# A change to a kernel

A Trainium2 kernel in Tile for eight cores. Each change is traced through the code before it is run; then its result is given, and at the end why.

## The inputs

From the reference program:

~~~python
D_MODEL = 1024
BATCH = 1
SEQ = 1024
DEPTH = 1
D_MIX = D_MODEL
D_ATTN = D_MIX // 2
D_POOL = D_MIX - D_ATTN
N_DIFF_HEADS = 4
DIFF_QK_DIM = D_ATTN // (2 * N_DIFF_HEADS)
DIFF_V_DIM = 2 * DIFF_QK_DIM
POOL_WINDOWS = (2, 4, 8, 16)
N_POOL_GROUPS = len(POOL_WINDOWS)
POOL_GROUP_DIM = D_POOL // N_POOL_GROUPS
D_IN_PROJ = 3 * D_ATTN + D_POOL
N_EXPERTS = 32
TOP_K = 4
D_FF = D_MODEL
SWIGLU_LIMIT = 7.0
SWIGLU_ALPHA = 1.702
Q_BLOCK = 128
MOE_BLOCK = 128
RMS_EPS = 1e-5
kernel_name = "hymba_style_diffattn_pool_moe_block"
_drawn_inputs = setup_float32
def setup_float32(seed: int = 0) -> dict:
    key = jax.random.key(0)
    ks = jax.random.split(key, 24)
    f32 = jnp.float32
    L = DEPTH
    def nrm(k, shape, scale):
        return jax.random.normal(k, shape, f32) * scale
    return {
        "x": nrm(ks[0], (BATCH, SEQ, D_MODEL), 1.0),
        "norm1_g": 1.0 + nrm(ks[1], (L, D_MODEL), 0.02),
        "w_in": nrm(ks[2], (L, D_MODEL, D_IN_PROJ), D_MODEL ** -0.5),
        "lambda_q1": nrm(ks[3], (L, DIFF_QK_DIM), 0.1),
        "lambda_k1": nrm(ks[4], (L, DIFF_QK_DIM), 0.1),
        "lambda_q2": nrm(ks[5], (L, DIFF_QK_DIM), 0.1),
        "lambda_k2": nrm(ks[6], (L, DIFF_QK_DIM), 0.1),
        "subln_g": 1.0 + nrm(ks[7], (L, DIFF_V_DIM), 0.02),
        "w_pool": nrm(ks[8], (L, N_POOL_GROUPS, POOL_GROUP_DIM, POOL_GROUP_DIM), POOL_GROUP_DIM ** -0.5),
        "b_pool": nrm(ks[9], (L, N_POOL_GROUPS, POOL_GROUP_DIM), 0.01),
        "pool_scale": 1.0 + nrm(ks[10], (L, D_POOL), 0.02),
        "w_out": nrm(ks[11], (L, D_MIX, D_MODEL), D_MIX ** -0.5),
        "norm2_g": 1.0 + nrm(ks[12], (L, D_MODEL), 0.02),
        "router_w": nrm(ks[13], (L, D_MODEL, N_EXPERTS), D_MODEL ** -0.5),
        "router_b": nrm(ks[14], (L, N_EXPERTS), 0.01),
        "w_gate": nrm(ks[15], (L, N_EXPERTS, D_MODEL, D_FF), D_MODEL ** -0.5),
        "b_gate": nrm(ks[16], (L, N_EXPERTS, D_FF), 0.01),
        "w_up": nrm(ks[17], (L, N_EXPERTS, D_MODEL, D_FF), D_MODEL ** -0.5),
        "b_up": nrm(ks[18], (L, N_EXPERTS, D_FF), 0.01),
        "w_down": nrm(ks[19], (L, N_EXPERTS, D_FF, D_MODEL), D_FF ** -0.5),
        "b_down": nrm(ks[20], (L, N_EXPERTS, D_MODEL), 0.01),
        "final_g": 1.0 + nrm(ks[21], (D_MODEL,), 0.02),
    }
def setup_float32(seed=0):
    import zlib
    import numpy as np
    out = dict(_drawn_inputs(seed))
    spreads = {}
    factors = {'lambda_q2': 34.365,
     'b_gate': 8.0,
     'b_up': 22.425,
     'b_down': 8.0,
     'final_g': 7.554,
     'b_pool': 2.893}
    for name, (base, spread) in spreads.items():
        noise = np.random.default_rng([zlib.crc32(name.encode()), seed]).standard_normal(out[name].shape)
        drawn = base * np.exp(spread * noise) if base else spread * noise
        out[name] = __import__('jax').numpy.asarray(drawn.astype(out[name].dtype))
    for name, factor in factors.items():
        out[name] = (out[name] * factor).astype(out[name].dtype)
    return out
def setup_inputs():
    return {k: jnp.asarray(v).astype(jnp.bfloat16) for k, v in setup_float32(0).items()}
~~~

## The kernel

This version passes the check below. Parts that the changes do not touch are left out, as marked.

~~~python
import contextlib
import ml_dtypes
import numpy as np
import concourse.bass as bass
from concourse import mybir
from concourse.kernels.custom_comms.operand import get_peer_info
from concourse.libnrt import PhysicalAddress
BF = mybir.dt.bfloat16
F32 = mybir.dt.float32
HF = mybir.dt.float16
I32 = mybir.dt.int32
ALU = mybir.AluOpType
ACTF = mybir.ActivationFunctionType
AX = mybir.AxisListType
GROUPS = [list(range(8))]
ENGS = [mybir.EngineType.PE, mybir.EngineType.DVE, mybir.EngineType.Activation, mybir.EngineType.SP,
        mybir.EngineType.Pool]
CAP = 256
TRASH = 1024
NEG = -1.0e30
def input_shard_spec():
    four = ("core_a", "core_b")
    return {
        "w_pool": (None, four, None, None),
        "b_pool": (None, four, None),
        "pool_scale": (None, four),
    }
C_ME, C_TRI, C_ONE, C_IOTA, C_PB = 0, 128, 256, 384, 640
N_COMMON = C_PB + 8 * 4 * 5
D_MO, D_M, D_OH = 0, 128, 896
D_TIE, D_ID = D_OH + 8, D_OH + 32
N_CORE = D_ID + 18
# ... lines 33 to 63 left out
def kernel(tc, ins, outs):
# ... lines 65 to 70 left out
    hbuf = nc.dram_tensor("hbuf", [1024 + 256, 1024], BF)
    hcopy = nc.dram_tensor("hcopy", [1024, 1024], BF)
    es = contextlib.ExitStack()
    with es:
# ... lines 75 to 79 left out
        def after(inst, first):
            tc.add_manual_dep(inst.ins, first.ins.name,
                              mybir.DependencyInfo(mybir.DependencyClass.Sync, mybir.DependencyReason.DATA),
                              reason="bulk loads stay behind the exchanges")
        rows = pa.tile([128, 128], BF, name="rows")
        nc.vector.memset(rows[:], 0.0)
        nc.sync.dma_start(rows[0:8, :], ins["norm1_g"][0].rearrange("(k p) -> k p", p=128))
        identt = cst.tile([128, 128], BF, name="identt")
        nc.scalar.dma_start(identt[:], t_ident[:, :])
        ident = identt[:]
        identh_ = cst.tile([128, 128], HF, name="identh_")
        nc.vector.tensor_copy(identh_[:], ident)
        identh = identh_[:]
        X = pa.tile([128, 8, 1024], BF, name="X", tag="X")
        W = pa.tile([128, 8, 4, 128], BF, name="W")
# ... lines 95 to 99 left out
        def load_x(e):
            for j in range(4):
                (nc.sync if j % 2 == 0 else nc.scalar).dma_start(X[:, e * 4 + j, :], xv[e, :, j, :])
        def load_wi(f):
            nc.sync.dma_start(W[:, :, f, :], wv[bass.ds(head, 1), :, :, f, :].rearrange("o p k c -> (o p) k c"))
# ... lines 105 to 109 left out
        def row(r, n, src):
            nc.gpsimd.dma_start(rows[r:r + n, :], src)
# ... lines 112 to 115 left out
        brows = pa.tile([128, 2, 128], BF, name="brows")
# ... lines 117 to 120 left out
        core = cst.tile([128, N_CORE], BF, name="core")
        nc.sync.dma_start(core[:], t_core[bass.ds(pid * 128, 128), :])
        common = cst.tile([128, N_COMMON], BF, name="common")
        nc.sync.dma_start(common[:], t_common[:, :])
        ones = common[:, C_ONE:C_ONE + 128]
        lamt = cst.tile([128, 4, 64], BF, name="lamt")
        for n, key in enumerate(("lambda_q1", "lambda_k1", "lambda_q2", "lambda_k2")):
            nc.gpsimd.dma_start(lamt[:, n, :], ins[key][:, :].to_broadcast([128, 64]))
        wpool = cst.tile([128, 128], BF, name="wpool")
        nc.gpsimd.dma_start(wpool[:], ins["w_pool"][0, 0])
        xo = mid.tile([128, 1024], BF, name="xo")
# ... lines 132 to 134 left out
        g2b = mid.tile([128, 1024], BF, name="g2b")
        nc.sync.dma_start(g2b[:], ins["norm2_g"][:, :].to_broadcast([128, 1024]))
        rw = mid.tile([128, 8, 32], BF, name="rw")
        nc.sync.dma_start(rw[:], ins["router_w"][0].rearrange("(k p) e -> p k e", p=128))
        rbb = mid.tile([128, 32], BF, name="rbb")
        nc.sync.dma_start(rbb[:], ins["router_b"][:, :].to_broadcast([128, 32]))
        wout = wp.tile([128, 8, 1024], BF, name="wout", tag="R", bufs=1)
# ... lines 142 to 144 left out
        zero = cst.tile([128, 512], BF, name="zero")
        nc.gpsimd.memset(zero[:], 0.0)
        wts, dyn = {}, {}
        def plan():
            for e in range(4):
# ... lines 150 to 155 left out
                for kind, q in [(kind, q) for q in range(4) for kind in "gu"] + [("d", q) for q in range(4)]:
                    cq = slice(q * 256, q * 256 + 256)
                    if (e, kind) == (1, "d"):
                        whole = whole or wp.tile([128, 8, 1024], BF, name="wd1", tag="R", bufs=1)
                        t = whole[:, :, cq]
                    else:
                        t = wp.tile([128, 8, 256], BF, name=f"w{kind}{e}{q}", tag="w")[:]
# ... lines 163 to 167 left out
        loader = plan()
        def pieces(n, gate=None):
            for _ in range(n):
                d = next(loader, None)
                if d is not None and gate is not None:
                    after(d, gate)
# ... lines 174 to 176 left out
        def big(shape, dt, name):
            return ps.tile(shape, dt, name=name, tag="big", bufs=2)
        def one(shape, dt, name):
            return ps.tile(shape, dt, name=name, tag="one", bufs=3)
        mhalf = cst.tile([128, 8], F32, name="mhalf")
        nc.gpsimd.memset(mhalf[:], -0.5)
        def rsqrt(dst, src, n, inv, scale=1.0):
            t = cst.tile([128, 8], F32, name="rs_t", bufs=3)
            nc.vector.tensor_scalar(t[:, :n], src, inv * scale, 1e-5 * scale, ALU.mult, ALU.add)
            nc.gpsimd.tensor_tensor(dst, t[:, :n], mhalf[:, :n], ALU.pow)
        gp = one([128, 8], BF, "gp")
        nc.tensor.transpose(gp[:], rows[0:8, :], ident[0:8, 0:8])
        g1 = cst.tile([128, 8], F32, name="g1")
        nc.vector.tensor_scalar(g1[:], gp[:], 1 / 16, None, ALU.mult)
        def junk():
            return pa.tile([128, 1024], BF, name="junk", tag="Em", bufs=4)
        ss = pa.tile([128, 8], F32, name="ss")
        rstd = pa.tile([128, 8], F32, name="rstd")
        hT = pa.tile([128, 2, 8, 512], HF, name="hT")
# ... lines 196 to 215 left out
        KVU = pa.tile([128, 8, 384], HF, name="KVU")
        kT = pa.tile([128, 2, 512], HF, name="kT")
        q0 = pa.tile([128, 512], HF, name="q0")
        q1 = pa.tile([128, 512], HF, name="q1")
# ... lines 220 to 245 left out
        rq = pa.tile([128, 4], F32, name="rq")
        nc.vector.tensor_scalar(rq[:], rstd[:, bass.ds(par * 4, 4)], 0.125, None, ALU.mult)
        nrq = pa.tile([128, 4], F32, name="nrq")
        nc.vector.tensor_scalar(nrq[:], rq[:], -1.0, None, ALU.mult)
        lt = cst.tile([128, 2, 64], F32, name="lt")
        nc.gpsimd.tensor_tensor(lt[:, 0], lamt[:, 0], lamt[:, 1], ALU.mult)
        nc.gpsimd.tensor_tensor(lt[:, 1], lamt[:, 2], lamt[:, 3], ALU.mult)
        ls = cst.tile([128, 2], F32, name="ls")
        nc.vector.tensor_reduce(ls[:], lt[:], AX.X, ALU.add)
        le = cst.tile([128, 2], F32, name="le")
        nc.scalar.activation(le[:], ls[:], ACTF.Exp)
        nlam = cst.tile([128, 1], F32, name="nlam")
        nc.vector.scalar_tensor_tensor(nlam[:], le[:, 1:2], -0.2, le[:, 0:1], ALU.add, ALU.subtract)
        SA = pa.tile([128, 8, 64], HF, name="SA")
        SP = pa.tile([128, 8, 64], HF, name="SP")
        so = pa.tile([128, 4], F32, name="so")
        ro = pa.tile([128, 4], F32, name="ro")
        def projvu(e):
            for j2 in range(2):
                vp = one([128, 2, 256], F32, "vp")
                for jj in range(2):
                    j = 2 * j2 + jj
                    n = e * 4 + j
                    for k in range(8):
                        nc.tensor.matmul(vp[:, jj, :], hT[:, e, k, j * 128:(j + 1) * 128], W[:, k, 2:4, :],
                                         start=k == 0, stop=k == 7)
                    nc.scalar.activation(KVU[:, n, 128:384], vp[:, jj, :], ACTF.Copy, scale=rstd[:, n:n + 1])
        st = {}
        O = ps.tile([128, 4, 128], F32, name="O")
        def scores(i):
            n = (i + 1) * 128
            qs = slice(i * 128, n)
            mx = pa.tile([128, 2], F32, name="mx", bufs=3)
            nb = pa.tile([128, 2], F32, name="nb", bufs=3)
            sm = pa.tile([128, 2], F32, name="sm", bufs=4)
            r = pa.tile([128, 2], F32, name="r", bufs=4)
            if i < 2:
                both = big([128, 2, 2, 256], F32, "S")
                Ss = [both[:, 0], both[:, 1]]
            else:
                Ss = [big([128, 2, 512], F32, "S")[:] for _ in range(2)]
            Es = []
            for m, qm in enumerate((q0, q1)):
                S = Ss[m]
                for e, mask in enumerate((common[:, C_ME:C_ME + 128], core[:, D_MO:D_MO + 128])):
                    nc.tensor.matmul(S[:, e, 0:n], qm[:, qs], kT[:, e, 0:n], start=True, stop=False)
                    nc.tensor.matmul(S[:, e, qs], ident, mask, start=False, stop=True)
                if i >= 2:
                    nc.vector.tensor_reduce(mx[:, m:m + 1], S[:, :, 0:n], AX.XY, ALU.max)
                    nc.vector.tensor_scalar(nb[:, m:m + 1], mx[:, m:m + 1], nrq[:, i:i + 1], None, ALU.mult)
            if i < 2:
                nc.vector.tensor_reduce(mx[:], both[:, :, :, 0:n], AX.XY, ALU.max)
                nc.vector.tensor_scalar(nb[:], mx[:], nrq[:, i:i + 1], None, ALU.mult)
            for m in range(2):
                Em = pa.tile([128, 2, 512], HF, name="Em", tag="Em", bufs=4)
                ex_ = nc.scalar.activation(Em[:, :, 0:n], Ss[m][:, :, 0:n], ACTF.Exp, bias=nb[:, m:m + 1],
                                           scale=rq[:, i:i + 1], accum_out=sm[:, m:m + 1])
                Es.append(Em)
            nc.vector.reciprocal(r[:], sm[:])
            rr = pa.tile([128, 1], F32, name="rr", bufs=4)
            nc.vector.scalar_tensor_tensor(rr[:], r[:, 1:2], sm[:, 0:1], nlam[:], ALU.mult, ALU.mult)
            D = pa.tile([128, 128], HF, name="D", bufs=3)
            nc.vector.tensor_scalar(D[:], ident, rr[:], None, ALU.mult)
            st[i] = (Es[0], Es[1], D, r[:, 0:1])
            return ex_
        def av(i):
            n = (i + 1) * 128
            E0, E1, D, r0 = st[i]
            ATs = pa.tile([128, 2, 512], HF, name="ATs", bufs=2)
            for e in range(2):
                AT = one([128, 512], F32, "AT")
                for j in range(i + 1):
                    js = slice(j * 128, (j + 1) * 128)
                    nc.tensor.matmul(AT[:, js], E0[:, e, js], ident, start=True, stop=False)
                    nc.tensor.matmul(AT[:, js], E1[:, e, js], D[:], start=False, stop=True)
                (nc.scalar.copy if e else nc.vector.tensor_copy)(ATs[:, e, 0:n], AT[:, 0:n])
            for e in range(2):
                for j in range(i + 1):
                    nc.tensor.matmul(O[:, i, :], ATs[:, e, j * 128:(j + 1) * 128], KVU[:, e * 4 + j, 128:256],
                                     start=e == 0 and j == 0, stop=e == 1 and j == i)
            nc.scalar.activation(jo[:], O[:, i, :], ACTF.Square, scale=r0, accum_out=so[:, i:i + 1])
        jo = pa.tile([128, 128], BF, name="jo")
        def subln(lo, hi):
            rsqrt(ro[:, lo:hi], so[:, lo:hi], hi - lo, 1 / 128)
            OT = one([128, 4, 128], HF, "OT")
            for i in range(lo, hi):
                On = pa.tile([128, 128], HF, name="On", bufs=3)
                nc.vector.tensor_scalar(On[:], O[:, i, :], ro[:, i:i + 1], st[i][3], ALU.mult, ALU.mult)
                nc.tensor.transpose(OT[:, i, :], On[:], identh)
            return nc.scalar.mul(SA[:, 2 * lo:2 * hi, :], OT[:, lo:hi, :].rearrange("p i (d c) -> p (i d) c", d=2), sg[:])
        def pooling():
            zp = one([128, 4, 128], F32, "zp")
            for i in range(4):
                mm = [(j, c) for j, c in ((i, 4 if i == 0 else 0), (4 + i, 5 if i == 0 else 1))]
                if i:
                    mm += [(i - 1, 2), (3 + i, 3)]
                for t, (j, c) in enumerate(mm):
                    nc.tensor.matmul(zp[:, i, :], KVU[:, j, 256:384], core[:, D_M + c * 128:D_M + (c + 1) * 128],
                                     start=t == 0, stop=t == len(mm) - 1)
            zs = pa.tile([128, 512], HF, name="zs")
            nc.vector.tensor_copy(zs[:], zp[:].rearrange("p a b -> p (a b)"))
            yp = one([128, 512], F32, "yp")
            nc.tensor.matmul(yp[:], wpool[:], zs[:], start=True, stop=True)
            nc.scalar.activation(SP[:], yp[:].rearrange("p (d c) -> p d c", d=8), ACTF.Identity,
                                 bias=pbs[:], scale=psc)
        RB = mid.tile([128, 2, 8, 64], HF, name="RB")
        scores(3)
        projvu(0)
        scores(2)
        projvu(1)
        cp = one([128, 128], BF, "cp")
        nc.tensor.transpose(cp[:], rows[:], ident)
        cols = cst.tile([128, 128], F32, name="cols")
        nc.vector.tensor_copy(cols[:], cp[:])
        bp2 = one([128, 2, 128], BF, "bp2")
        for a in range(2):
            nc.tensor.transpose(bp2[:, a, :], brows[:, a, :], ident)
        cand = cst.tile([128, 2, 128], BF, name="cand")
        nc.scalar.copy(cand[:], bp2[:])
        sg = cst.tile([128, 1], F32, name="sg")
        nc.gpsimd.tensor_scalar_mul(sg[:], cols[:, R_SG:R_SG + 1], 0.8)
        psc = cols[:, R_PS:R_PS + 1]
        pbs = cst.tile([128, 1], F32, name="pbs")
        nc.gpsimd.tensor_tensor(pbs[:], psc, cols[:, R_BP:R_BP + 1], ALU.mult)
        av(3)
        scores(1)
        gate = scores(0)
        av(2)
        pooling()
        pieces(3, gate)
        av(1)
        av(0)
        subln(2, 4)
        sa = subln(0, 2)
        with tc.collective(replica_groups=GROUPS, shared_outs=[RB[:]], sems=2) as cc:
            inc_p = cc.remote_dma_broadcast_einops(RB[:, 1], SP[:], remote_sem=cc.sems[0],
                                                   rearrange="R p S c -> S p R c")
            inc_a = cc.remote_dma_broadcast_einops(RB[:, 0], SA[:], remote_sem=cc.sems[1],
                                                   rearrange="R p S c -> S p R c")
            cc.wait_inc(cc.sems[0], inc_p, acquire=[RB[:, 1]])
            op = big([128, 1024], F32, "op")
            for f in (4, 5, 6, 7):
                for half in range(2):
                    hs = slice(half * 512, half * 512 + 512)
                    c = f % 4
                    nc.tensor.matmul(op[:, hs], RB[:, 1, 2 * c:2 * c + 2, :].rearrange("p r c -> p (r c)"),
                                     wout[:, f, hs], start=f == 4, stop=False)
            cc.wait_inc(cc.sems[1], inc_a, acquire=[RB[:, 0]])
        pieces(5, sa)
        identf = cst.tile([128, 128], F32, name="identf")
        nc.gpsimd.tensor_copy(identf[:], ident)
        rwg = mid.tile([128, 8, 32], F32, name="rwg")
        nc.gpsimd.tensor_tensor(rwg[:], rw[:], cols[:, R_G2:R_G2 + 8].unsqueeze(2).to_broadcast([128, 8, 32]), ALU.mult)
        x1 = mid.tile([128, 1024], F32, name="x1")
        s2 = mid.tile([128, 2], F32, name="s2")
        xx = pa.tile([128, 2, 1024], F32, name="xx", tag="X")
        x1T, xg1 = xx[:, 0].rearrange("p (k c) -> p k c", k=8), xx[:, 1]
        for half in range(2):
            hs = slice(half * 512, half * 512 + 512)
            for c in range(4):
                nc.tensor.matmul(op[:, hs], RB[:, 0, 2 * c:2 * c + 2, :].rearrange("p r c -> p (r c)"),
                                 wout[:, c, hs], start=False, stop=c == 3)
        for half in range(2):
            hs = slice(half * 512, half * 512 + 512)
            nc.vector.tensor_tensor(x1[:, hs], op[:, hs], xo[:, hs], ALU.add)
            nc.scalar.activation(junk()[:, hs], x1[:, hs], ACTF.Square, scale=1 / 32, accum_out=s2[:, half:half + 1])
        t2 = mid.tile([128, 1], F32, name="t2")
        nc.vector.tensor_scalar(t2[:], s2[:, 0:1], s2[:, 1:2], 1e-5, ALU.add, ALU.add)
        r2 = mid.tile([128, 1], F32, name="r2")
# ... lines 415 to 422 left out
        h2 = mid.tile([128, 1024], BF, name="h2")
        nc.vector.tensor_scalar(h2[:, 0:512], xg1[:, 0:512], r2[:], None, ALU.mult)
        nc.scalar.activation(h2[:, 512:1024], xg1[:, 512:1024], ACTF.Copy, scale=r2[:])
        Gall = mid.tile([128, 8, 32], F32, name="Gall")
        with tc.collective(replica_groups=GROUPS, shared_outs=[hbuf[0:1024, :], Gall[:]], sems=2) as cc:
            inc_h = cc.remote_dma_broadcast_einops(hbuf[0:1024, 0:512], h2[:, 0:512], remote_sem=cc.sems[0],
                                                   repeat="R p n -> S (R p) n")
            lp = one([128, 32], F32, "lp")
            for k in range(8):
                nc.tensor.matmul(lp[:], x1T[:, k, :], rwg[:, k, :], start=k == 0, stop=k == 7)
            lg = mid.tile([128, 32], F32, name="lg")
            nc.vector.scalar_tensor_tensor(lg[:], lp[:], r2[:], rbb[:], ALU.mult, ALU.add)
            v8 = mid.tile([128, 8], F32, name="v8")
            nc.vector.max(v8[:], lg[:])
            nv = mid.tile([128, 1], F32, name="nv")
            nc.vector.tensor_scalar(nv[:], v8[:, 0:1], -1.0, None, ALU.mult)
            ex = mid.tile([128, 32], F32, name="ex")
            exi = nc.scalar.activation(ex[:], lg[:], ACTF.Exp, bias=nv[:])
            nc.vector.tensor_copy(v8[:, 4:8], v8[:, 0:1].to_broadcast([128, 4]))
            rest = mid.tile([128, 32], F32, name="rest")
            nc.vector.match_replace(rest[:], v8[:], lg[:], -3.0e38)
            G = mid.tile([128, 32], F32, name="G")
            nc.vector.tensor_tensor(G[:], rest[:], lg[:], ALU.not_equal)
            er = mid.tile([128, 1], F32, name="er")
# ... lines 447 to 449 left out
            with tc.issue_after(exi.ins):
                nc.scalar.activation(nv[:], nv[:], ACTF.Silu)
            inc_g = cc.remote_dma_broadcast_einops(Gall[:], G[:], remote_sem=cc.sems[1],
                                                   repeat="R p e -> S p R e")
            inc_h += cc.remote_dma_broadcast_einops(hbuf[0:1024, 512:1024], h2[:, 512:1024], remote_sem=cc.sems[0],
                                                    repeat="R p n -> S (R p) n")
            cc.wait_inc(cc.sems[1], inc_g, acquire=[Gall[:]])
            cc.wait_inc(cc.sems[0], inc_h, acquire=[hbuf[0:1024, :]])
        ps_cm.__exit__(None, None, None)
        pa_cm.__exit__(None, None, None)
        mo = es.enter_context(tc.sbuf_pool(name="mo", bufs=1))
        pm = es.enter_context(tc.psum_pool(name="pm", bufs=1))
        Gl = mo.tile([128, 8, 4], F32, name="Gl")
        got = nc.vector.tensor_copy(Gl[:, :, 0:2], Gall[:, :, bass.ds(pid * 4, 2)])
        pieces(2, got)
        fgb = mo.tile([128, 1024], BF, name="fgb")
        nc.sync.dma_start(fgb[:], ins["final_g"][:].unsqueeze(0).to_broadcast([128, 1024]))
        bdn = mo.tile([128, 1024], BF, name="bdn")
        nc.gpsimd.memset(bdn[:], 0.0)
        nc.sync.dma_start(bdn[0:32, :], ins["b_down"][0])
        mask = mo.tile([128, 8, 4], BF, name="mask")
        maskall = mo.tile([128, 8, 32], BF, name="maskall")
        R5 = mo.tile([128, 8, 4, 5], BF, name="R5")
        nc.gpsimd.tensor_copy(R5[:].rearrange("p a b c -> p (a b c)"), common[:, C_PB:C_PB + 160])
        posm = mo.tile([128, 4, 8], F32, name="posm")
        left = mo.tile([128, 4], I32, name="left")
        words = mo.tile([128, 2], I32, name="words")
        cts = mo.tile([128, 4], F32, name="cts")
        def tables(lo):
            sl = slice(lo, lo + 2)
            nc.vector.tensor_scalar(mask[:, :, sl], Gl[:, :, sl], 0.0, None, ALU.is_gt)
            pp = pm.tile([128, 8, 2], F32, name="pp", tag="s", bufs=1)
            nc.tensor.matmul(pp[:], common[:, C_TRI:C_TRI + 128], mask[:, :, sl], start=True, stop=False)
            for b in range(7):
                nc.tensor.matmul(pp[:, b + 1:8, :], ones, mask[:, b:b + 1, sl].to_broadcast([128, 7 - b, 2]),
                                 start=False, stop=b == 6)
            nc.vector.tensor_tensor(posm[:, sl, :], pp[:].rearrange("p b s -> p s b"),
                                    mask[:, :, sl].rearrange("p b s -> p s b"), ALU.mult)
            nc.vector.tensor_copy(R5[:, :, sl, 3], Gl[:, :, sl])
            nc.vector.tensor_tensor(R5[:, :, sl, 4], Gl[:, :, sl], R5[:, :, sl, 3], ALU.subtract)
        def width_word(lo, flag):
            wf = mo.tile([128, 2], F32, name="wf", bufs=2)
            nc.vector.tensor_scalar(wf[:], cts[:, lo:lo + 2], 32.0, float(CAP), ALU.max, ALU.min)
            wd = mo.tile([128, 1], F32, name="wd", bufs=2)
            nc.vector.scalar_tensor_tensor(wd[:], wf[:, 1:2], 256.0, wf[:, 0:1], ALU.mult, ALU.add)
            if flag is None:
                nc.vector.tensor_scalar(words[:, lo // 2:lo // 2 + 1], wd[:], -257.0, None, ALU.add)
            else:
                nc.vector.scalar_tensor_tensor(words[:, lo // 2:lo // 2 + 1], wd[:], -257.0, flag, ALU.add, ALU.add)
        tables(0)
        iota = common[:, C_IOTA:C_IOTA + CAP]
        toff = mo.tile([128, 2], F32, name="toff")
        nc.gpsimd.iota(toff[:], [[128, 2]], base=TRASH, channel_multiplier=1, allow_small_or_imprecise_dtypes=True)
        idxs, gsl, xgs = {}, {}, {}
        def select(pos, r5, src, split):
            Sel = mo.tile([128, 8, CAP], BF, name="Sel", bufs=2)
            lp2 = pm.tile([128, 2, 5], F32, name="lp2", tag="s", bufs=1)
            ls2 = mo.tile([128, 2, 5], F32, name="ls2", bufs=5)
            ig = mo.tile([128, 2], I32, name="ig", bufs=5)
            xg = []
            for ts in ((0,), (1,)) if split else ((0, 1),):
                lo, hi = ts[0], ts[-1] + 1
# ... lines 512 to 520 left out
                for t in ts:
                    g = mo.tile([128, 1024], BF, name="xg", bufs=8)
                    last = nc.gpsimd.indirect_dma_start(
                        g[:], None, src[:, :], bass.IndirectOffsetOnAxis(ap=ig[:, t:t + 1], axis=0))
                    xg.append(g)
            tv = mo.tile([128, 2], F32, name="tv", bufs=5)
            nc.vector.tensor_scalar(tv[:], ls2[:, :, 2], -1.0, 1.0, ALU.mult, ALU.add)
            isx = mo.tile([128, 2], I32, name="isx", bufs=5)
            nc.vector.tensor_tensor(tv[:], tv[:], toff[:], ALU.mult)
            dv = nc.vector.tensor_tensor(isx[:], tv[:], ig[:], ALU.add)
            gs = mo.tile([128, 2], F32, name="gs", bufs=5)
            nc.vector.tensor_tensor(gs[:], ls2[:, :, 3], ls2[:, :, 4], ALU.add)
            nc.vector.tensor_scalar(gs[:], gs[:], 1 / 1.702, None, ALU.mult)
            return xg, isx, gs, last, pe, dv
        def lists(e):
            xgs[e], idxs[e], gsl[e], last, pe, dv = select(posm[:, e, :], R5[:, :, e, :], hbuf, e == 0)
            return last, pe, dv
        def xpose(xg):
            xT = mo.tile([128, 8, CAP], BF, name="xT", bufs=2)
            for t in range(2):
                tp = pm.tile([128, 8, 128], BF, name="tpx", tag="tp", bufs=2)
                for k in range(8):
                    mm = nc.tensor.transpose(tp[:, k, :], xg[t][:, k * 128:(k + 1) * 128], ident)
                nc.scalar.copy(xT[:, 0:4, t * 128:(t + 1) * 128], tp[:, 0:4])
                ev = nc.vector.tensor_copy(xT[:, 4:8, t * 128:(t + 1) * 128], tp[:, 4:8])
            return xT, mm, ev
        work = []
        for w in range(3):
            work.append([mo.tile([128, CAP], BF, name=f"work{w}{c}") for c in "gsu"])
            for t in work[-1]:
                nc.gpsimd.memset(t[:], 0.0)
        yTs = [mo.tile([128, 8, CAP], BF, name=f"yTs{w}") for w in range(2)]
        for t in yTs:
            nc.gpsimd.memset(t[:], 0.0)
        last, pe, dv = lists(0)
        pieces(4, last)
        shapes = []
        def widths(n):
            engs = (nc.tensor, nc.vector, nc.scalar)
            word = nc.values_load(words[0:1, n:n + 1], engines=ENGS if n == 0 else ENGS[:3], min_val=0, max_val=(1 << 17) - 1)
            for i in range(2):
                shapes.append([eng.shape_register(2 * n + i) for eng in engs])
            for j, eng in enumerate(engs):
                eng.move_shape([shapes[2 * n][j], shapes[2 * n + 1][j]], [[(1, (word & 255) + 1)], [(1, ((word >> 8) & 255) + 1)]])
            return word
        nc.vector.tensor_scalar(maskall[:], Gall[:], 0.0, None, ALU.is_gt)
        ct = pm.tile([128, 32], F32, name="ct", tag="y", bufs=2)
        for b in range(8):
            nc.tensor.matmul(ct[:], ones, maskall[:, b, :], start=b == 0, stop=b == 7)
        cnt = mo.tile([128, 8, 4], F32, name="cnt")
        ctc = nc.vector.tensor_copy(cnt[:].rearrange("p c s -> p (c s)"), ct[:])
        own = core[:, D_OH:D_OH + 8]
        oh8 = mo.tile([128, 2, 8], F32, name="oh8")
# ... lines 574 to 576 left out
        flag = mo.tile([128, 1], F32, name="flag")
        nc.vector.tensor_reduce(flag[:], cnt[:].rearrange("p c s -> p (c s)"), AX.X, ALU.max)
        nc.vector.tensor_scalar(flag[:], flag[:], float(CAP), 65536.0, ALU.is_gt, ALU.mult)
        width_word(0, flag[:])
        wm = pm.tile([128, 512], F32, name="wm", tag="gu", bufs=3)
        with tc.issue_after(pe.ins):
            for n in range(8):
                nc.tensor.matmul(wm[:], ident, common[:, 0:512], start=n == 0, stop=n == 7)
        pieces(26 - 9 - 3 - 5 - 2 - 4, last)
        xT, mm, ev = xpose(xgs[0])
        with tc.issue_after(mm.ins):
            word0 = widths(0)
        last, pe, dv = lists(1)
        V = nc.vector
        bgs = mo.tile([128, 2, 4, 8], F32, name="bgs")
        own_b = cols[:, R_BG:R_BG + 32].rearrange("p (a s f) -> p a s f", a=2, s=2)
        nc.gpsimd.tensor_copy(bgs[:, 0, 0:2, :], own_b[:, 0])
        nc.gpsimd.tensor_scalar_add(bgs[:, 1, 0:2, :], own_b[:, 1], 1.0)
        def hidden(aT, f, wg, wu, xT, b_g, b_u, sr):
            gu = pm.tile([128, 2, CAP], F32, name="gu", tag="gu", bufs=3)
            for a, wt in enumerate((wg, wu)):
                for k in range(8):
                    nc.tensor.matmul(gu[:, a, :].shape_from_register(sr[0]), wt[:, k, :],
                                     xT[:, k, :].shape_from_register(sr[0]), start=k == 0, stop=k == 7)
            gm, sl, um = work[f % 3]
            nc.vector.tensor_scalar(gm[:].shape_from_register(sr[1]), gu[:, 0, :].shape_from_register(sr[1]),
                                    b_g, 7.0, ALU.add, ALU.min)
            nc.scalar.activation(sl[:].shape_from_register(sr[2]), gm[:].shape_from_register(sr[2]), ACTF.Silu,
                                 scale=1.702)
            nc.vector.tensor_scalar(um[:].shape_from_register(sr[1]), gu[:, 1, :].shape_from_register(sr[1]),
                                    b_u, 8.0, ALU.add, ALU.min)
            nc.vector.scalar_tensor_tensor(aT[:, f, :], um[:], -6.0, sl[:], ALU.max, ALU.mult)
        def down(yT, d, wd, aT, sr):
            yp = pm.tile([128, CAP], F32, name="yp", tag="y", bufs=2)
            for f in range(8):
                nc.tensor.matmul(yp[:].shape_from_register(sr[0]), wd[:, f, :],
                                 aT[:, f, :].shape_from_register(sr[0]), start=f == 0, stop=f == 7)
            if d % 2:
                nc.vector.tensor_scalar(yT[:, d, :].shape_from_register(sr[1]), yp[:].shape_from_register(sr[1]),
                                        1.0, None, ALU.mult)
            else:
                nc.scalar.activation(yT[:, d, :].shape_from_register(sr[2]), yp[:].shape_from_register(sr[2]),
                                     ACTF.Copy)
        def put(yT, lo, hi, t, gs, rowv, ix):
            tp = pm.tile([128, hi - lo, 128], BF, name="tpy", tag="tp", bufs=2)
            for d in range(lo, hi):
                nc.tensor.transpose(tp[:, d - lo, :], yT[:, d, t * 128:(t + 1) * 128], ident)
            yb = mo.tile([128, (hi - lo) * 128], BF, name="yb", tag="yb", bufs=4)
            nc.vector.tensor_scalar(yb[:], tp[:].rearrange("p a b -> p (a b)"), gs[:, t:t + 1], None, ALU.mult)
            return nc.gpsimd.indirect_dma_start(
                rowv, bass.IndirectOffsetOnAxis(ap=ix[:, t:t + 1], axis=0), yb[:], None, compute_op=ALU.add)
        def overflow():
            def tiles(n, shape):
                return [wp.tile(shape, BF, name="ov", tag="w") for _ in range(n)]
            H, A, wg, wu = [tiles(4, [128, 8, 256]) for _ in range(4)]
            Sel, xTo, aTo = [tiles(2, [128, 4, 512]) for _ in range(3)]
            with tc.If(word0 > 65535, preferred_fallthrough_block=False):
                with tc.collective(replica_groups=GROUPS, shared_outs=[hcopy[:, :]], sems=1) as cc:
                    inc = cc.remote_dma_broadcast_einops(hcopy[:, :], h2[:], remote_sem=cc.sems[0],
                                                         repeat="R p n -> S (R p) n")
                    cc.wait_inc(cc.sems[0], inc, acquire=[hcopy[:, :]])
                for q in range(4):
                    nc.sync.dma_start(H[q][:], hcopy[:, q * 256:q * 256 + 256].rearrange("(b p) n -> p b n", p=128))
                for q in range(4):
                    V.memset(A[q][:], 0.0)
                for slot in range(4):
                    rem = nc.values_load(left[0:1, slot:slot + 1], engines=ENGS[:4], min_val=0, max_val=768)
                    with tc.If(rem > 0, preferred_fallthrough_block=False):
                        ex = nc.sync.value_load(eid[0:1, slot:slot + 1], min_val=0, max_val=31)
                        def load(key, t):
                            src = ins[key][0].rearrange("e (k p) n -> e p k n", p=128)
                            for q in range(4):
                                nc.sync.dma_start(t[q][:], src[bass.ds(ex, 1), :, :, q * 256:q * 256 + 256]
                                                  .rearrange("o p k n -> (o p) k n"))
                        more(slot, 256, 128, H, A, wg, wu, Sel, xTo, aTo, load)
                        with tc.If(rem > 128, preferred_fallthrough_block=False):
                            more(slot, 384, 512, H, A, wg, wu, Sel, xTo, aTo, load)
                        with tc.If(rem > 640, preferred_fallthrough_block=False):
                            more(slot, 896, 128, H, A, wg, wu, Sel, xTo, aTo, load)
                with tc.collective(replica_groups=GROUPS, shared_outs=[t[:] for t in H], sems=1) as cc:
                    inc = 0
                    for q in range(4):
                        inc += cc.remote_dma_broadcast_einops(H[q][:], A[q][:], remote_sem=cc.sems[0],
                                                              rearrange="R p S c -> S p R c")
                    cc.wait_inc(cc.sems[0], inc, acquire=[t[:] for t in H])
                for q in range(4):
                    for r in range(8):
                        qs = slice(q * 256, q * 256 + 256)
                        V.tensor_tensor(x1[:, qs], x1[:, qs], H[q][:, r, :], ALU.add)
        def more(slot, first, n, H, A, wg, wu, Sel, xTo, aTo, load):
            def bank():
                return pm.tile([128, 512], F32, name="ob", tag="gu", bufs=3)
            load("w_gate", wg)
            load("w_up", wu)
            pos = mo.tile([128, 8], F32, name="pos", bufs=2)
            V.tensor_scalar(pos[:], posm[:, slot, :], float(-first), None, ALU.add)
            gsc = mo.tile([128, 8], F32, name="gsc", bufs=2)
            V.tensor_scalar(gsc[:], Gl[:, :, slot], 1 / 1.702, None, ALU.mult)
            for b in range(8):
                for lo in range(0, n, CAP):
                    w = min(CAP, n - lo)
                    if lo:
                        V.tensor_scalar(pos[:, b:b + 1], pos[:, b:b + 1], float(-CAP), None, ALU.add)
                    V.tensor_scalar(Sel[b // 4][:, b % 4, lo:lo + w], iota[:, 0:w], pos[:, b:b + 1], None, ALU.is_equal)
            for d in range(8):
# ... lines 682 to 685 left out
                V.tensor_copy(xTo[d // 4][:, d % 4, 0:n], xp[:, 0:n])
            for f in range(8):
                fs = slice(f % 2 * 128, f % 2 * 128 + 128)
                gp_, up_ = bank(), bank()
                for ps_, wt in ((gp_, wg), (up_, wu)):
                    for k in range(8):
                        nc.tensor.matmul(ps_[:, 0:n], wt[f // 2][:, k, fs], xTo[k // 4][:, k % 4, 0:n], start=k == 0, stop=k == 7)
                t1 = mo.tile([128, 1024], BF, name="t1", tag="xg", bufs=8)
                t2_ = mo.tile([128, 1024], BF, name="t2_", tag="xg", bufs=8)
                gm, sl, um = t1[:, 0:n], t1[:, 512:512 + n], t2_[:, 0:n]
                V.tensor_scalar(gm, gp_[:, 0:n], bgs[:, 0, slot, f:f + 1], 7.0, ALU.add, ALU.min)
                nc.scalar.activation(sl, gm, ACTF.Silu, scale=1.702)
                V.tensor_scalar(um, up_[:, 0:n], bgs[:, 1, slot, f:f + 1], 8.0, ALU.add, ALU.min)
                V.scalar_tensor_tensor(aTo[f // 4][:, f % 4, 0:n], um, -6.0, sl, ALU.max, ALU.mult)
            load("w_down", wg)
            for t in range(n // 128):
                tp = pm.tile([128, 8, 128], BF, name="tps", tag="tp", bufs=2)
                for b in range(8):
                    nc.tensor.transpose(tp[:, b, :], Sel[b // 4][:, b % 4, t * 128:t * 128 + 128], ident)
                V.tensor_copy(xTo[t // 2][:, t % 2 * 2:t % 2 * 2 + 2, :].rearrange("p a c -> p (a c)"),
                              tp[:].rearrange("p a b -> p (a b)"))
            Y = [t[:].rearrange("p a c -> p (a c)").rearrange("p (t n) -> p t n", t=2) for t in Sel]
# ... lines 708 to 724 left out
        def assign():
            tie = core[:, D_TIE:D_TIE + 16]
            Dk = mo.tile([128, 16], F32, name="Dk")
            V.tensor_tensor(Dk[:].rearrange("p (c s) -> p c s", s=2), cnt[:, :, 2:4],
                            tie.rearrange("p (c s) -> p c s", s=2), ALU.add)
            cmpd = mo.tile([128, 16, 16], F32, name="cmpd")
            V.tensor_tensor(cmpd[:], Dk[:].unsqueeze(1).to_broadcast([128, 16, 16]),
                            Dk[:].unsqueeze(2).to_broadcast([128, 16, 16]), ALU.is_gt)
            rD = mo.tile([128, 16], F32, name="rD")
            V.tensor_reduce(rD[:], cmpd[:], AX.X, ALU.add)
            L = mo.tile([128, 8], F32, name="L")
            V.tensor_tensor(L[:], cnt[:, :, 0], cnt[:, :, 1], ALU.add)
            V.tensor_tensor(L[:], L[:], core[:, D_TIE + 16:D_TIE + 24], ALU.add)
            cmpl = mo.tile([128, 8, 8], F32, name="cmpl")
            rL = mo.tile([128, 8], F32, name="rL")
            ro8 = mo.tile([128, 8], F32, name="ro8")
            r_own = mo.tile([128, 2], F32, name="r_own")
            oh = mo.tile([128, 2, 16], F32, name="oh")
            for n in range(2):
# ... lines 744 to 749 left out
                if n == 0:
                    pick = mo.tile([128, 8, 16], F32, name="pick")
# ... lines 752 to 754 left out
                    pl = mo.tile([128, 8], F32, name="pl")
                    V.tensor_reduce(pl[:], pick[:], AX.X, ALU.add)
                    V.tensor_tensor(L[:], L[:], pl[:], ALU.add)
            eo = mo.tile([128, 2, 16], F32, name="eo")
            eid = mo.tile([128, 4], I32, name="eid")
            V.tensor_tensor(eo[:], oh[:], core[:, D_ID:D_ID + 16].unsqueeze(1).to_broadcast([128, 2, 16]), ALU.mult)
            eidf = mo.tile([128, 2], F32, name="eidf")
            V.tensor_reduce(eidf[:], eo[:], AX.X, ALU.add)
            V.tensor_copy(eid[:, 2:4], eidf[:])
            gsel = mo.tile([128, 8, 16], F32, name="gsel", bufs=2)
# ... lines 765 to 770 left out
            ce = mo.tile([128, 2, 16], F32, name="ce")
# ... lines 772 to 777 left out
            V.tensor_copy(eid[:, 0:2], core[:, D_ID + 16:D_ID + 18])
            V.tensor_scalar(cts[:], cts[:], float(-CAP), 0.0, ALU.add, ALU.max)
            V.tensor_copy(left[:], cts[:])
            for n in range(2):
                dyn[n] = nc.sync.value_load(eid[0:1, 2 + n:3 + n], min_val=0, max_val=31)
            bsel = mo.tile([128, 2, 8, 16], F32, name="bsel")
            for n in range(2):
                nc.gpsimd.tensor_tensor(bsel[:], cand[:].rearrange("p a (j f) -> p a f j", f=8),
                                        oh[:, n:n + 1, :].unsqueeze(1).to_broadcast([128, 2, 8, 16]), ALU.mult)
                V.tensor_reduce(bgs[:, :, 2 + n, :], bsel[:], AX.X, ALU.add)
            V.tensor_scalar(bgs[:, 1, 2:4], bgs[:, 1, 2:4], 1.0, None, ALU.add)
            return eid
        scat = {}
        idx2 = []
        for e in range(4):
            sr = shapes[e]
            aT = mo.tile([128, 8, CAP], BF, name="aT", bufs=2)
            for f in range(8):
                fs = slice(f % 2 * 128, f % 2 * 128 + 128)
                if (e, f) == (0, 2):
# ... lines 798 to 800 left out
                if (e, f) == (0, 6):
                    last, _, _ = lists(3)
                    for part in range(2):
                        t2_ = mo.tile([128, 2], I32, name=f"idx2{part}")
                        V.tensor_scalar(t2_[:], idxs[3][:], 2, part, ALU.mult, ALU.add)
                        idx2.append(t2_)
                if (e, f) == (1, 4):
                    widths(1)
                hidden(aT, f, wts[e, "g", f // 2][:, :, fs], wts[e, "u", f // 2][:, :, fs], xT,
                       bgs[:, 0, e, f:f + 1], bgs[:, 1, e, f:f + 1], sr)
                if f % 2:
                    pieces(0 if (e, f) < (0, 5) else 10 if (e, f) == (0, 5) else 2, last if (e, f) == (0, 5) else None)
            nxt = xpose(xgs[e + 1])[0] if e < 3 else None
            yT = yTs[e % 2]
            parts = 2 if e == 3 else 1
            for part in range(parts):
                nd = 8 // parts
                for d in range(part * nd, part * nd + nd):
                    down(yT, d, wts[e, "d", d // 2][:, :, d % 2 * 128:d % 2 * 128 + 128], aT, sr)
                    if d % 2 and e != 1:
                        pieces(1)
                for t in range(2):
                    rowv = hbuf[:, :] if parts == 1 else hbuf[:, :].rearrange("r (h c) -> (r h) c", h=2)
                    sc = put(yT, part * nd, part * nd + nd, t, gsl[e], rowv, idxs[e] if parts == 1 else idx2[part])
                    scat.setdefault((e, part), []).append(sc)
                    if t:
                        tc.declare_no_dep(sc.ins, prev.ins, query=mybir.DependencyQuery.ANY, reason="disjoint rows")
# ... lines 828 to 831 left out
            if e == 0:
                Gb = mid.tile([128, 128], BF, name="Gb")
                nc.gpsimd.memset(Gb[:], 0.0)
                nc.gpsimd.tensor_copy(Gb[:, 0:32], G[:])
                gT = pm.tile([128, 128], BF, name="gT", tag="tp", bufs=2)
                nc.tensor.transpose(gT[:], Gb[:], ident)
                gTs = mid.tile([128, 128], BF, name="gTs")
                nc.scalar.copy(gTs[:], gT[:])
                for half in range(2):
                    hs = slice(half * 512, half * 512 + 512)
                    bp = pm.tile([128, 512], F32, name="bp", tag="y", bufs=2)
# ... lines 843 to 846 left out
        RY = wp.tile([128, 8, 1024], BF, name="RY", tag="R", bufs=1)
        with tc.collective(replica_groups=GROUPS, shared_outs=[RY[:]], sems=2) as cc:
            incs = []
            with tc.issue_after(scat[3, 1][1].ins):
                mark = nc.gpsimd.memset(flag[:], 0.0)
            for h in range(2):
                with tc.issue_after(mark.ins):
                    incs.append(cc.remote_dma_broadcast_einops(
                        RY[:, :, h * 512:h * 512 + 512], hbuf[0:1024, h * 512:h * 512 + 512],
                        remote_sem=cc.sems[h], rearrange="R (S p) n -> S p R n"))
                if h == 0:
                    send = nc.cur_bb.bb.instructions[-1]
                    for o in scat[3, 1]:
                        tc.declare_no_dep(send, o.ins, query=mybir.DependencyQuery.ANY, reason="disjoint columns")
            for h in range(2):
                cc.wait_inc(cc.sems[h], incs[h], acquire=[RY[:, :, h * 512:h * 512 + 512]])
        overflow()
        m8 = lamt[:, 0:2].rearrange("p a c -> p (a c)")
        nc.gpsimd.tensor_scalar(m8, ident, -8.0, None, ALU.mult)
        xh = mo.tile([128, 1024], BF, name="xh", tag="xg", bufs=8)
        xl = mo.tile([128, 1024], BF, name="xl", tag="xg", bufs=8)
        ob = mo.tile([128, 1024], BF, name="ob", tag="xg", bufs=8)
        XF = wp.tile([128, 1024], F32, name="XF", tag="w")
        OA = [wp.tile([128, 8, 256], BF, name=f"OA{c}", tag="w") for c in range(4)]
        s3 = fin.tile([128, 4], F32, name="s3")
# ... lines 872 to 874 left out
        for c in range(4):
            cs = slice(c * 256, c * 256 + 256)
            sp = pm.tile([128, 256], F32, name="sp", tag="y" if c < 2 else "gu", bufs=2 if c < 2 else 3)
            sps.append(sp)
            nc.tensor.matmul(sp[:], ident, xh[:, cs], start=True, stop=False)
            nc.tensor.matmul(sp[:], ident, xl[:, cs], start=False, stop=False)
# ... lines 881 to 888 left out
        t3 = fin.tile([128, 2], F32, name="t3")
        r3 = fin.tile([128, 1], F32, name="r3")
# ... lines 891 to 900 left out
        with tc.collective(replica_groups=GROUPS, shared_outs=[o[:] for o in OA], sems=4) as cc:
            for arm in tc.SwitchCoreId([mybir.EngineType.Pool, mybir.EngineType.SP], n=128):
# ... lines 903 to 907 left out
                if rank == 0:
                    cc.wait_entry_barrier(synchronizes=[o[:] for o in OA])
                    for h in range(2):
                        nc.sync.dma_start(ov[h][:, 0, :], ob[h * 64:h * 64 + 64, :])
                for c in range(4):
                    cs = slice(c * 256, c * 256 + 256)
                    if rank == 0:
                        cc.wait_inc(cc.sems[c], sum(p.peer_dma_mask.bit_count() for p in peers), acquire=[OA[c][:]])
                        for h in range(2):
                            nc.sync.dma_start(ov[h][:, 1:8, cs], OA[c][h * 64:h * 64 + 64, 1:8, :])
# ... lines 918 to 922 left out
~~~

## The check

Each version is built for the chip and then run in the instruction-level simulator with its race detector on. The run must end, and the outputs must be finite and agree with the reference within bounds. A version can fail by a data race, a semaphore race, a deadlock, NaN or inf, wrong values, a read of memory that it has not written, or a refusal by the build. The simulator fills memory that was never written with NaN and refuses most reads of bytes that still belong to an earlier tile. Tile gives a tile its slot at its first write; tiles of one tag take their slots in the order in which the code first writes them, while other ready work may be reordered; a deadlock over slots is found when the kernel is built.

## Change 1, to the kernel above

~~~diff
--- before.py
+++ after.py
@@ -367,21 +367,16 @@
         psc = cols[:, R_PS:R_PS + 1]
         pbs = cst.tile([128, 1], F32, name="pbs")
         nc.gpsimd.tensor_tensor(pbs[:], psc, cols[:, R_BP:R_BP + 1], ALU.mult)
-        av(3)
-        scores(1)
-        gate = scores(0)
-        av(2)
-        pooling()
-        pieces(3, gate)
-        av(1)
-        av(0)
-        subln(2, 4)
-        sa = subln(0, 2)
         with tc.collective(replica_groups=GROUPS, shared_outs=[RB[:]], sems=2) as cc:
+            pooling()
             inc_p = cc.remote_dma_broadcast_einops(RB[:, 1], SP[:], remote_sem=cc.sems[0],
                                                    rearrange="R p S c -> S p R c")
-            inc_a = cc.remote_dma_broadcast_einops(RB[:, 0], SA[:], remote_sem=cc.sems[1],
-                                                   rearrange="R p S c -> S p R c")
+            av(3)
+            scores(1)
+            gate = scores(0)
+            av(2)
+            pieces(3, gate)
+            av(1)
             cc.wait_inc(cc.sems[0], inc_p, acquire=[RB[:, 1]])
             op = big([128, 1024], F32, "op")
             for f in (4, 5, 6, 7):
@@ -390,6 +385,11 @@
                     c = f % 4
                     nc.tensor.matmul(op[:, hs], RB[:, 1, 2 * c:2 * c + 2, :].rearrange("p r c -> p (r c)"),
                                      wout[:, f, hs], start=f == 4, stop=False)
+            av(0)
+            subln(2, 4)
+            sa = subln(0, 2)
+            inc_a = cc.remote_dma_broadcast_einops(RB[:, 0], SA[:], remote_sem=cc.sems[1],
+                                                   rearrange="R p S c -> S p R c")
             cc.wait_inc(cc.sems[1], inc_a, acquire=[RB[:, 0]])
         pieces(5, sa)
         identf = cst.tile([128, 128], F32, name="identf")
@@ -545,10 +545,10 @@
                 ev = nc.vector.tensor_copy(xT[:, 4:8, t * 128:(t + 1) * 128], tp[:, 4:8])
             return xT, mm, ev
         work = []
-        for w in range(3):
-            work.append([mo.tile([128, CAP], BF, name=f"work{w}{c}") for c in "gsu"])
-            for t in work[-1]:
-                nc.gpsimd.memset(t[:], 0.0)
+        for w in range(2):
+            work.append([mo.tile([128, CAP], F32 if c == "g" else BF, name=f"work{w}{c}") for c in "gsu"])
+        b7 = mo.tile([128, 1], F32, name="b7")
+        nc.gpsimd.memset(b7[:], 7 * 1.702)
         yTs = [mo.tile([128, 8, CAP], BF, name=f"yTs{w}") for w in range(2)]
         for t in yTs:
             nc.gpsimd.memset(t[:], 0.0)
@@ -590,7 +590,7 @@
         V = nc.vector
         bgs = mo.tile([128, 2, 4, 8], F32, name="bgs")
         own_b = cols[:, R_BG:R_BG + 32].rearrange("p (a s f) -> p a s f", a=2, s=2)
-        nc.gpsimd.tensor_copy(bgs[:, 0, 0:2, :], own_b[:, 0])
+        nc.gpsimd.tensor_scalar(bgs[:, 0, 0:2, :], own_b[:, 0], -1.0, 7.0, ALU.mult, ALU.add)
         nc.gpsimd.tensor_scalar_add(bgs[:, 1, 0:2, :], own_b[:, 1], 1.0)
         def hidden(aT, f, wg, wu, xT, b_g, b_u, sr):
             gu = pm.tile([128, 2, CAP], F32, name="gu", tag="gu", bufs=3)
@@ -598,11 +598,11 @@
                 for k in range(8):
                     nc.tensor.matmul(gu[:, a, :].shape_from_register(sr[0]), wt[:, k, :],
                                      xT[:, k, :].shape_from_register(sr[0]), start=k == 0, stop=k == 7)
-            gm, sl, um = work[f % 3]
-            nc.vector.tensor_scalar(gm[:].shape_from_register(sr[1]), gu[:, 0, :].shape_from_register(sr[1]),
-                                    b_g, 7.0, ALU.add, ALU.min)
+            gm, sl, um = work[f % 2]
+            nc.scalar.activation(gm[:].shape_from_register(sr[2]), gu[:, 0, :].shape_from_register(sr[2]), ACTF.Relu,
+                                 scale=-1.0, bias=b_g)
             nc.scalar.activation(sl[:].shape_from_register(sr[2]), gm[:].shape_from_register(sr[2]), ACTF.Silu,
-                                 scale=1.702)
+                                 scale=-1.702, bias=b7[:])
             nc.vector.tensor_scalar(um[:].shape_from_register(sr[1]), gu[:, 1, :].shape_from_register(sr[1]),
                                     b_u, 8.0, ALU.add, ALU.min)
             nc.vector.scalar_tensor_tensor(aT[:, f, :], um[:], -6.0, sl[:], ALU.max, ALU.mult)
@@ -692,9 +692,10 @@
                         nc.tensor.matmul(ps_[:, 0:n], wt[f // 2][:, k, fs], xTo[k // 4][:, k % 4, 0:n], start=k == 0, stop=k == 7)
                 t1 = mo.tile([128, 1024], BF, name="t1", tag="xg", bufs=8)
                 t2_ = mo.tile([128, 1024], BF, name="t2_", tag="xg", bufs=8)
-                gm, sl, um = t1[:, 0:n], t1[:, 512:512 + n], t2_[:, 0:n]
-                V.tensor_scalar(gm, gp_[:, 0:n], bgs[:, 0, slot, f:f + 1], 7.0, ALU.add, ALU.min)
-                nc.scalar.activation(sl, gm, ACTF.Silu, scale=1.702)
+                t3_ = mo.tile([128, 512], F32, name="t3_", tag="xg", bufs=8)
+                gm, sl, um = t3_[:, 0:n], t1[:, 512:512 + n], t2_[:, 0:n]
+                nc.scalar.activation(gm, gp_[:, 0:n], ACTF.Relu, scale=-1.0, bias=bgs[:, 0, slot, f:f + 1])
+                nc.scalar.activation(sl, gm, ACTF.Silu, scale=-1.702, bias=b7[:])
                 V.tensor_scalar(um, up_[:, 0:n], bgs[:, 1, slot, f:f + 1], 8.0, ALU.add, ALU.min)
                 V.scalar_tensor_tensor(aTo[f // 4][:, f % 4, 0:n], um, -6.0, sl, ALU.max, ALU.mult)
             load("w_down", wg)
@@ -785,6 +786,7 @@
                 nc.gpsimd.tensor_tensor(bsel[:], cand[:].rearrange("p a (j f) -> p a f j", f=8),
                                         oh[:, n:n + 1, :].unsqueeze(1).to_broadcast([128, 2, 8, 16]), ALU.mult)
                 V.tensor_reduce(bgs[:, :, 2 + n, :], bsel[:], AX.X, ALU.add)
+            V.tensor_scalar(bgs[:, 0, 2:4], bgs[:, 0, 2:4], -1.0, 7.0, ALU.mult, ALU.add)
             V.tensor_scalar(bgs[:, 1, 2:4], bgs[:, 1, 2:4], 1.0, None, ALU.add)
             return eid
         scat = {}
~~~

### Trace

1. The diff, hunk by hunk.
 - Hunks 1 and 2: `pooling()`, `av(3)`, `scores(1)`, `scores(0)`, `av(2)`, `pieces(3, gate)` and `av(1)` move inside the RB collective. The pooling send goes out before the attention work. `av(0)`, both `subln` calls and the SA send follow the wait on `cc.sems[0]` and the first half of the `op` matmuls. Touched: PSUM tags `big` and `one`, bank tile `O`, RB, SP, SA, two semaphores.
 - Hunk 3: `work` goes from 3 to 2 sets, the "g" tile becomes F32, the memset loop over the work tiles is gone, and a new `b7` is set to 7*1.702.
 - Hunk 4: `bgs[:, 0, 0:2]` becomes 7 - b instead of b.
 - Hunk 5: in `hidden`, gm is made on ScalarE by Relu, Silu takes scale -1.702 and bias `b7`, and the index is `f % 2`.
 - Hunk 6: the same in `more`, with a new tile `t3_` in tag "xg".
 - Hunk 7: `bgs[:, 0, 2:4]` becomes 7 - b in `assign`.

2. Names read by the moved calls. `pooling()` reads KVU columns 256:384, written by `projvu(0)` and `projvu(1)`, which stand above. It also reads `core`, `wpool`, `pbs` and `psc`, where `pbs` is written just above the collective. `jo` is created before any `av` call. `sg` is written before `subln`. Every operand has its writer ahead of it.

3. Can PSUM slots lock up in the new order? The tag `big` has 2 slots. S for i=3 takes two, i=2 takes two, `scores(1)` one, `scores(0)` one, then `op` takes one. `op` needs the slot of `scores(1)`, whose readers are the max reduction and two Exp activations. Those Exps write `Em` slots. The four `Em` slots hold E(3) and E(2); E(1) needs `av(3)`, E(0) needs `av(2)`. `av(3)` precedes `scores(1)`, and `av(2)` needs E(2), D(2) and slots of `one` and `ATs`. None of these depends on `op` or on a remote arrival, so the cycle is not there. `op` stays live across `av(0)` and `subln`, which use only `one` (three rotating slots) and `O`.

4. Could `op`'s open accumulation be cleared by `av(0)`? `op` is [128,1024] F32, 4096 bytes, two banks, and each half opens with `start=f == 4`. `av(0)` writes `AT` (tag `one`) and `O`, which are other banks. By the Trainium skill's PSUM page a first_mm clears bits only in the 2 KiB bank it writes, over the quadrants written. In `O`, the start for i=0 clears bits of groups 1 to 3, which are already complete, and data stays. `op`'s later `start=False` matmuls therefore still add.

5. Semaphores of that collective. `cc.sems[0]` receives only the SP broadcast (`inc_p`), waited with acquire `RB[:, 1]`; `cc.sems[1]` receives only the SA broadcast (`inc_a`), waited with acquire `RB[:, 0]`. Each core sends SP before its wait on `cc.sems[0]` and SA before its wait on `cc.sems[1]`, so no core waits on something sent only after that wait. RB halves 0 and 1 are disjoint. Order is the same on all cores. Nothing is wrong here.

6. Is the new gate arithmetic right? Old: min(x + b, 7), then Silu(1.702·). New: gm = relu(-x + (7 - b)) = max(0, 7 - (x + b)), and 7 - gm = min(x + b, 7). Silu gets -1.702·gm + 11.914 = 1.702·(7 - gm). For x + b = 9: gm = 0, argument 11.914, matching 7·1.702. For x + b = 1: gm = 6, argument 1.702. Slots 0 and 1 get 7 - b from `own_b`; slots 2 and 3 get it in `assign` after the reduction loop. In `more`, `bgs` is read with the same meaning. The values agree. ScalarE may read PSUM, and the bias operands are [128,1] F32.

7. Sizes. `t3_` is 512·4 = 2048 bytes, the size of the other "xg" tiles. The work tiles go from 3·3·512 = 4608 bytes to 2·(1024 + 512 + 512) = 4096 bytes, plus a small `b7`. Space does not grow materially.

8. What did the removed memsets provide? `hidden` writes `gm`, `sl` and `um` through `.shape_from_register(sr[...])`. The registers hold `(word & 255) + 1` and `((word >> 8) & 255) + 1`, from counts clamped by `tensor_scalar(wf[:], cts[:, lo:lo + 2], 32.0, float(CAP), ALU.max, ALU.min)`. With 1024 tokens, 4 choices and 32 experts the mean count is 4096/32 = 128. So a typical width is about 128 of CAP = 256.
 Then the last line is `nc.vector.scalar_tensor_tensor(aT[:, f, :], um[:], -6.0, sl[:], ALU.max, ALU.mult)`. It carries no register shape, and reads all 256 columns of `um` and `sl`.

9. First trip, e=0, f=0, width say 128: `sl` and `um` of `work[0]` have columns 0..127 written. The vector instruction reads columns 128..255 of both. Who wrote those? Before, `nc.gpsimd.memset(t[:], 0.0)` over every work tile. Now there is no such line; `b7` and `yTs` are still memset, the work tiles are not. At f=1 `work[1]` is in the same state. At f=2 `work[0]` is reused with the same width, so the tail remains unwritten. At e=1 a wider count would read still more unwritten columns; the tail is covered only after a width of 256 had occurred.

10. Does something render that read harmless? `down` reads `aT[:, f, :].shape_from_register(sr[0])`, so the bad tail of `aT` stays out of the matmuls, and `yTs` keeps its memset. The output values might therefore be right. The read itself remains: `mo` is entered after `pa_cm.__exit__`, so its bytes are either never written or left from the earlier pool's tiles. Both are what the check forbids. The step-5 and step-3 findings do not precede it with any failure.

11. Could every width be 256 and hide it? Counts on all experts sum to 4096, so at most 16 of 32 experts can reach 256; some core has a narrower slot on any input. With random router weights nearly all are narrower.

12. Weighing. The collective reordering, the PSUM order and the Relu algebra hold on the printed lines. The fault is the lost initialisation of `sl` and `um` beside a full-width read in `hidden`, certain on every schedule and met at e=0, f=0 on nearly any core. NaN in `aT`'s tail could only come after the read. The forecast is a refused read of unwritten or stale bytes.

Verdict before the run: it reads memory that it has not written, or goes out of bounds (chance of passing: 4 in 100).

### Result

The version read memory that it had not written, or went out of bounds.

~~~text
concourse.bass_interp.WorkerFailure: Worker process crashed during simulation: 1 (exit code 1), 2 (exit code 1), 3 (exit code 1), 4 (exit code 1), 5 (exit code 1), 6 (exit code 1), 7 (exit code 1), 8 (exit code 1)
Worker 1 raised RuntimeError: Attempt to read data for sbuf tensor work0u_898 (id: 148) accessed memory that's potentially conflicting with
- xx_783 (line 401, id: 119)
(The other workers' errors are in this exception's `raised`, and on stderr.)
~~~

## Trying a fix

Step 9 found it: worker 1's refused `work0u` read is the full-width `um` read beyond its register width, into bytes still belonging to `xx`. Tails of `sl` and `um` need initial values; `gm` is only read at register width. `more` writes every column it reads.

~~~diff
--- before.py
+++ after.py
@@ -548,4 +548,6 @@
         for w in range(2):
             work.append([mo.tile([128, CAP], F32 if c == "g" else BF, name=f"work{w}{c}") for c in "gsu"])
+            for t in work[-1][1:]:
+                nc.gpsimd.memset(t[:], 0.0)
         b7 = mo.tile([128, 1], F32, name="b7")
         nc.gpsimd.memset(b7[:], 7 * 1.702)
~~~

The four memsets give all 256 columns of both `sl` and both `um` tiles a finite value, and Tile orders them after the last use of `xx` and before the first `hidden` writes. No tile is added, so the space total stays. The remaining risk is a fault the early crash hid: the reordered RB collective did run before it, but the new Relu path, the overflow branch and the output values have not been checked yet. Chance of passing: 85 in 100.

The patched version passed the check.

The run confirms the forecast: the four memsets cure the read of unwritten columns, and no second fault showed; the patched version was not run on a chip. They give back part of the initialisation the change had removed and nothing else of it. The reordered collective and the Relu path passed only together with the rest, so neither is proven alone. For `more`, "writes every column it reads" holds for `gm`, `sl` and `um`; for the rest it partly guesses at left-out lines.

## Why change 1 failed

A tile that VectorE reads over its full width needs a writer for every column, whatever width the register gives. Before the change, `nc.gpsimd.memset(t[:], 0.0)` over the work tiles supplied one for the columns that the shape register left out.

On a chip the stale columns would reach only the tail of `aT`, which `down` does not read, so by the code the tail never enters an output and the checker alone objects (not run).

The trace in hindsight. The forecast was right. Steps 8 and 9 decided it. Step 9's "a wider count would read still more unwritten columns" is false: the read is always 256 columns, and a wider count writes more of them, leaving fewer unwritten. The result settles step 10's doubt between bytes "never written or left from the earlier pool's tiles" for `work0u` on worker 1: they were an earlier tile's. Step 6 covered `more` and `assign`, parts of which are left out; the patched version passed with its algebra unchanged. The printed result does not show whether any count exceeded 256, so whether `more` ran is open.

To carry over. When a change removes the memset of a scratch tile, compare the width of every write with the width of every read: a write through `shape_from_register` beside a full-tile VectorE read needs the initialisation, while a tile written and read at the same register width does not.
